# PE warm-up matmuls at the start of the projection phase: a mix of bf16 and float32r forms, narrow column widths and half-row tiles over two PSUM banks

A Trainium2 kernel in Tile, reviewed for correctness before it was run.

## The reference

~~~python
import jax, jax.numpy as jnp
from jax import lax
import numpy as np
D_MODEL = 1024
BATCH = 1
SEQ = 128
DEPTH = 1
DEC_BATCH = 1
DEC_SEQ = 1024
PAST_LEN = 128
GRID_W = 64
HEAD_DIM = 64
N_HEADS_A = 8
N_KV_A = 2
N_HEADS_B = 8
N_KV_B = 2
WIDTH_A = N_HEADS_A * HEAD_DIM
WIDTH_B = N_HEADS_B * HEAD_DIM
MIX_WIDTH = WIDTH_A + WIDTH_B
KV_W_A = N_KV_A * HEAD_DIM
KV_W_B = N_KV_B * HEAD_DIM
SPLIT_SIZES = (WIDTH_A, KV_W_A, KV_W_A, WIDTH_A, WIDTH_B, KV_W_B, KV_W_B, WIDTH_B)
SPLIT_IDX = tuple(int(v) for v in np.cumsum(SPLIT_SIZES)[:-1])
IN_WIDTH = int(sum(SPLIT_SIZES))
Q_BLOCK = 128
WINDOW = 128
ROPE_THETA = 10000.0
EPS = 1e-6
NEG_INF = -1e30
kernel_name = "hybrid_parallel_gqa_window_diffusion_step"
def rmsnorm(x, gain):
    xf = x.astype(jnp.float32)
    y = xf * lax.rsqrt(jnp.mean(xf * xf, axis=-1, keepdims=True) + EPS)
    return (y * gain.astype(jnp.float32)).astype(x.dtype)
def modulation(cond, w_mod, b_mod):
    m = (jax.nn.silu(cond) @ w_mod + b_mod)[..., None, :]
    shift, scale, gate = jnp.split(m, 3, axis=-1)
    return shift, scale, gate
def axial_rope(n_tokens):
    rows = n_tokens // GRID_W
    row = jnp.repeat(jnp.arange(rows, dtype=jnp.float32), GRID_W)
    col = jnp.tile(jnp.arange(GRID_W, dtype=jnp.float32), rows)
    n_freq = HEAD_DIM // 4
    inv = ROPE_THETA ** (-jnp.arange(n_freq, dtype=jnp.float32) / n_freq)
    ar = row[:, None] * inv[None, :]
    ac = col[:, None] * inv[None, :]
    ang = jnp.concatenate([ar, ar, ac, ac], axis=-1)
    return jnp.cos(ang)[:, None, :], jnp.sin(ang)[:, None, :]
def apply_rope(x, cos, sin):
    xf = x.astype(jnp.float32)
    r1, r2, c1, c2 = jnp.split(xf, 4, axis=-1)
    rot = jnp.concatenate([-r2, r1, -c2, c1], axis=-1)
    return (xf * cos + rot * sin).astype(x.dtype)
def project(h, w_in, qn_a, kn_a, qn_b, kn_b):
    b, t, _ = h.shape
    p = h @ w_in
    q_a, k_a, v_a, g_a, q_b, k_b, v_b, g_b = jnp.split(p, SPLIT_IDX, axis=-1)
    q_a = rmsnorm(q_a.reshape(b, t, N_HEADS_A, HEAD_DIM), qn_a)
    k_a = rmsnorm(k_a.reshape(b, t, N_KV_A, HEAD_DIM), kn_a)
    v_a = v_a.reshape(b, t, N_KV_A, HEAD_DIM)
    q_b = rmsnorm(q_b.reshape(b, t, N_HEADS_B, HEAD_DIM), qn_b)
    k_b = rmsnorm(k_b.reshape(b, t, N_KV_B, HEAD_DIM), kn_b)
    v_b = v_b.reshape(b, t, N_KV_B, HEAD_DIM)
    return q_a, k_a, v_a, g_a, q_b, k_b, v_b, g_b
def sink_column(sink, kv, shape_prefix):
    s = sink.astype(jnp.float32).reshape(kv, -1)[:, :, None, None]
    return jnp.broadcast_to(s, shape_prefix + (1,))
def gqa_dense(q, k, v, sink=None):
    b, t, h, d = q.shape
    kv = k.shape[2]
    qg = q.reshape(b, t, kv, h // kv, d)
    s = jnp.einsum('btkgd,bskd->bkgts', qg, k).astype(jnp.float32) * (d ** -0.5)
    if sink is not None:
        s = jnp.concatenate([sink_column(sink, kv, s.shape[:-1]), s], axis=-1)
        p = jax.nn.softmax(s, axis=-1)[..., 1:]
    else:
        p = jax.nn.softmax(s, axis=-1)
    o = jnp.einsum('bkgts,bskd->btkgd', p.astype(v.dtype), v)
    return o.reshape(b, t, h * d)
def global_attn_latent(q, k_lat, v_lat, k_ctx, v_ctx):
    b, n, h, d = q.shape
    kv = k_lat.shape[2]
    g = h // kv
    k_all = jnp.concatenate([k_ctx, k_lat], axis=1)
    v_all = jnp.concatenate([v_ctx, v_lat], axis=1)
    nb = n // Q_BLOCK
    qb = q.reshape(b, nb, Q_BLOCK, kv, g, d).transpose(1, 0, 2, 3, 4, 5)
    def one_block(qblk):
        s = jnp.einsum('bqkgd,bskd->bkgqs', qblk, k_all).astype(jnp.float32) * (d ** -0.5)
        p = jax.nn.softmax(s, axis=-1).astype(v_all.dtype)
        return jnp.einsum('bkgqs,bskd->bqkgd', p, v_all)
    o = lax.map(one_block, qb)
    return o.transpose(1, 0, 2, 3, 4, 5).reshape(b, n, h * d)
def window_attn_latent(q, k_lat, v_lat, k_ctx, v_ctx, sink):
    b, n, h, d = q.shape
    kv = k_lat.shape[2]
    g = h // kv
    nb = n // Q_BLOCK
    pad = ((0, 0), (Q_BLOCK, Q_BLOCK), (0, 0), (0, 0))
    kp = jnp.pad(k_lat, pad).reshape(b, nb + 2, Q_BLOCK, kv, d)
    vp = jnp.pad(v_lat, pad).reshape(b, nb + 2, Q_BLOCK, kv, d)
    kband = jnp.concatenate([kp[:, :-2], kp[:, 1:-1], kp[:, 2:]], axis=2)
    vband = jnp.concatenate([vp[:, :-2], vp[:, 1:-1], vp[:, 2:]], axis=2)
    qb = q.reshape(b, nb, Q_BLOCK, kv, g, d)
    scale = d ** -0.5
    s_band = jnp.einsum('bnqkgd,bnskd->bnkgqs', qb, kband).astype(jnp.float32) * scale
    qpos = jnp.arange(Q_BLOCK)[:, None]
    kpos = jnp.arange(3 * Q_BLOCK)[None, :] - Q_BLOCK
    rel = kpos - qpos
    abs_j = (jnp.arange(nb) * Q_BLOCK)[:, None, None] + kpos[None]
    valid = (jnp.abs(rel)[None] <= WINDOW) & (abs_j >= 0) & (abs_j < n)
    s_band = jnp.where(valid[None, :, None, None], s_band, NEG_INF)
    s_ctx = jnp.einsum('bnqkgd,bskd->bnkgqs', qb, k_ctx).astype(jnp.float32) * scale
    n_ctx = k_ctx.shape[1]
    s = jnp.concatenate([sink_column(sink, kv, s_ctx.shape[:-1]), s_ctx, s_band], axis=-1)
    p = jax.nn.softmax(s, axis=-1).astype(v_lat.dtype)
    p_ctx = p[..., 1:1 + n_ctx]
    p_band = p[..., 1 + n_ctx:]
    o = (jnp.einsum('bnkgqs,bskd->bnqkgd', p_ctx, v_ctx)
         + jnp.einsum('bnkgqs,bnskd->bnqkgd', p_band, vband))
    return o.reshape(b, n, h * d)
def merge_out(o_a, g_a, o_b, g_b, w_out):
    return jnp.concatenate([o_a * jax.nn.silu(g_a), o_b * jax.nn.silu(g_b)], axis=-1) @ w_out
def setup_inputs(seed: int = 0) -> dict:
    key = jax.random.key(seed)
    ks = jax.random.split(key, 20)
    f32 = jnp.float32
    nrm = lambda k, shape, s: jax.random.normal(k, shape, f32) * s
    return {
        "x_prompt": nrm(ks[0], (BATCH, SEQ, D_MODEL), 1.0),
        "x_sample": nrm(ks[1], (DEC_BATCH, DEC_SEQ, D_MODEL), 1.0),
        "cache_k_a": nrm(ks[2], (DEC_BATCH, DEPTH, PAST_LEN, N_KV_A, HEAD_DIM), 1.0),
        "cache_v_a": nrm(ks[3], (DEC_BATCH, DEPTH, PAST_LEN, N_KV_A, HEAD_DIM), 1.0),
        "cache_k_b": nrm(ks[4], (DEC_BATCH, DEPTH, PAST_LEN, N_KV_B, HEAD_DIM), 1.0),
        "cache_v_b": nrm(ks[5], (DEC_BATCH, DEPTH, PAST_LEN, N_KV_B, HEAD_DIM), 1.0),
        "c": nrm(ks[6], (DEC_BATCH, D_MODEL), 1.0),
        "c_ctx": nrm(ks[7], (D_MODEL,), 1.0),
        "w_mod": nrm(ks[8], (DEPTH, D_MODEL, 3 * D_MODEL), 0.02),
        "b_mod": nrm(ks[9], (DEPTH, 3 * D_MODEL), 0.02),
        "norm_gain": 1.0 + nrm(ks[10], (DEPTH, D_MODEL), 0.02),
        "w_in": nrm(ks[11], (DEPTH, D_MODEL, IN_WIDTH), D_MODEL ** -0.5),
        "qn_a": 1.0 + nrm(ks[12], (DEPTH, HEAD_DIM), 0.02),
        "kn_a": 1.0 + nrm(ks[13], (DEPTH, HEAD_DIM), 0.02),
        "qn_b": 1.0 + nrm(ks[14], (DEPTH, HEAD_DIM), 0.02),
        "kn_b": 1.0 + nrm(ks[15], (DEPTH, HEAD_DIM), 0.02),
        "sink_b": nrm(ks[16], (DEPTH, N_HEADS_B), 0.5),
        "w_out": nrm(ks[17], (DEPTH, MIX_WIDTH, D_MODEL), MIX_WIDTH ** -0.5),
    }
def reference(x_prompt, x_sample, cache_k_a, cache_v_a, cache_k_b, cache_v_b, c, c_ctx,
              w_mod, b_mod, norm_gain, w_in, qn_a, kn_a, qn_b, kn_b, sink_b, w_out):
    n_lat = x_sample.shape[1]
    cos, sin = axial_rope(n_lat)
    xp = x_prompt
    xs = x_sample
    new_k_a, new_v_a, new_k_b, new_v_b = [], [], [], []
    for l in range(DEPTH):
        shift, scale, gate = modulation(c_ctx, w_mod[l], b_mod[l])
        h = rmsnorm(xp, norm_gain[l]) * (1.0 + scale) + shift
        q_a, k_a, v_a, g_a, q_b, k_b, v_b, g_b = project(h, w_in[l], qn_a[l], kn_a[l], qn_b[l], kn_b[l])
        o_a = gqa_dense(q_a, k_a, v_a)
        o_b = gqa_dense(q_b, k_b, v_b, sink_b[l])
        xp = xp + gate * merge_out(o_a, g_a, o_b, g_b, w_out[l])
        new_k_a.append(k_a)
        new_v_a.append(v_a)
        new_k_b.append(k_b)
        new_v_b.append(v_b)
        shift, scale, gate = modulation(c, w_mod[l], b_mod[l])
        h = rmsnorm(xs, norm_gain[l]) * (1.0 + scale) + shift
        q_a, k_a, v_a, g_a, q_b, k_b, v_b, g_b = project(h, w_in[l], qn_a[l], kn_a[l], qn_b[l], kn_b[l])
        q_a = apply_rope(q_a, cos, sin)
        k_a = apply_rope(k_a, cos, sin)
        q_b = apply_rope(q_b, cos, sin)
        k_b = apply_rope(k_b, cos, sin)
        o_a = global_attn_latent(q_a, k_a, v_a, cache_k_a[:, l], cache_v_a[:, l])
        o_b = window_attn_latent(q_b, k_b, v_b, cache_k_b[:, l], cache_v_b[:, l], sink_b[l])
        xs = xs + gate * merge_out(o_a, g_a, o_b, g_b, w_out[l])
    nk_a = jnp.stack(new_k_a, axis=1)
    nv_a = jnp.stack(new_v_a, axis=1)
    nk_b = jnp.stack(new_k_b, axis=1)
    nv_b = jnp.stack(new_v_b, axis=1)
    return (xp, xs, nk_a, nv_a, nk_b, nv_b)
_drawn_inputs = setup_inputs
def setup_inputs(seed=0):
    import zlib
    import numpy as np
    out = dict(_drawn_inputs(seed))
    spreads = {}
    factors = {'cache_k_a': 8.0,
     'cache_v_a': 8.0,
     'cache_k_b': 7.668,
     'cache_v_b': 6.31,
     'norm_gain': 3.059,
     'qn_a': 8.0,
     'kn_a': 2.791,
     'qn_b': 8.0,
     'kn_b': 3.039,
     'sink_b': 8.0}
    for name, (base, spread) in spreads.items():
        noise = np.random.default_rng([zlib.crc32(name.encode()), seed]).standard_normal(out[name].shape)
        drawn = base * np.exp(spread * noise) if base else spread * noise
        out[name] = __import__('jax').numpy.asarray(drawn.astype(out[name].dtype))
    for name, factor in factors.items():
        out[name] = (out[name] * factor).astype(out[name].dtype)
    return out
~~~

## The kernel before

This version passed the check below.

Parts that the change does not touch are left out, as marked.

~~~python
from contextlib import ExitStack
import numpy as np
import concourse.bass as bass
import concourse.tile as tile
from concourse import mybir
from concourse._compat import with_exitstack
F32 = mybir.dt.float32
F32R = mybir.dt.float32r
BF16 = mybir.dt.bfloat16
AF = mybir.ActivationFunctionType
ALU = mybir.AluOpType
AX = mybir.AxisListType
PSUM = bass.MemoryType.PSUM
DRAM = bass.MemoryType.DRAM
P = 128
D = 1024
KT = D // P
HD = 64
NT = 9
TOK = NT * P
NL = 8
GRID_W = 64
THETA = 10000.0
EPS = 1e-6
NEG = -1e30
CQ = {0: 0, 1: 1280}
CG = {0: 768, 1: 2048}
CKV = {0: 512, 1: 1792}
WRAW = 3
PROMPT_AT = 32
KS = (4, 5, 0, 1, 6, 7, 2, 3)
PL_DVE = (4,)
LAG = 2
LEAD = 4
EARLY = (0, 2)
LOADED = 4
NAT_AT = (0, 1, 2, 3)
NAT_FIRST = (0, 1, 2, 3)
MX_AT = (-4, -3, -2, -2, -1, 4, 5, 5, 7, 7, 8, 8)
MX_FIRST = (0, 1, 2, 3, 3, 4, 4, 5, 6, 7, 7, 8)
MX_LEAD = 4
LAST_END = (1, 3, 5, 7)
SPLIT_LAG = 2
LATE = (6, 6, 6, 6)
LATE_PUT = 9
LATE_LAG = 1
WO_POOL = (3, 12, 15)
WO_DVE = (13,)
WO_LOW = (14,)
MX_STEPS = 56
WO_LATE = {12: 9, 13: 10, 11: 21, 15: 21, 14: 24}
WO_STEPS = ((0, 4, 4), (1, 5, 5), (2, 6), (3, 7), (4, 8, 6), (5, 9), (6, 11), (7, 12, 10), (8, 12), (9, 13), (10, 14))
TURN = 3
QUERY_AT = (0, 2, 3, 6)
PAD = 2
X_FROM = 2
SECOND_FROM = 5
LOADS = (1, 2, "m", 3, 4, "w", "m", "w", "m", 5, 6)
WARM = (16, 1, 5)
FULL = 1
MROWS_ACT = (7,)
SOON = 8
TURNED = ((), (), (), (0,), (1, 2), (3,), (4, 5), (6, 7), (), ())
BEHIND = ((), (), (), (), (0,), (1, 2), (3,), (4, 5), (6,), (7,))
WIDE = 5
LOADLEAD = 5
OUTRATE = 2.0
POOL_LO = ("gb",)
NOG = 5
PES = 15
SPLIT = 10
GATE_LATE = 2
ENDS = ((1, 3, 5), (1, 2, 3, 6))
QTS = 5
PROMPT_LEAD = 4
PROMPT_PV = "CCAC"
PROMPT_PL = ()
LOW_DVE = (-2, -1)
PROMPT_EX = (1, 2)
PROMPT_RATE = 4
HELD = 2
END_RATE = 2.5
EX_AT = (2, 2, 5)
ROWS_AT = (1, 1, 4, 6)
KV_ORDER = [0] + list(range(1, NT))
GATE_AT = (3, 7)
QUERY_LAST = (0, 1, 3, 5)
CACHE_AT = 8
VC_AT = 4
ONES_AT = 19
KEY_AT = (1, 3, 4)
KEY_TURN = (0, 3)
KEY_LAST = (0, 4)
AHEAD = 3
THIRDS = [(0, 512), (512, 768), (768, TOK)]
GROUP = (1, 2, 4)
def place(t):
    return (t - 1) % NT
def in_order(tc, engines=None):
    last = {}
    for ins in tc.nc.cur_bb.bb.instructions:
        e = ins.engine
        if engines is not None and e not in engines:
            continue
        if e in last:
            tc.add_manual_dep(ins, last[e].name,
                              mybir.DependencyInfo(mybir.DependencyClass.NoSync, mybir.DependencyReason.DATA),
                              reason="in_order")
        last[e] = ins
@with_exitstack
def hybrid_step(ctx, tc, x_prompt, x_sample, cache_k_a, cache_v_a, cache_k_b, cache_v_b,
# ... lines 112 to 118 left out
    dram = ctx.enter_context(tc.tile_pool(name="dram", bufs=1, space=DRAM))
    q_dram = [[dram.tile([P, 1024], F32, name=f"qd{t}_{m}") for m in range(2)] for t in range(NT)]
    g_dram = dram.tile([16 * HD, TOK], F32, name="gd")
    gate_row = dram.tile([2, D], F32, name="gate_row")
    gate_part = dram.tile([4, 2, 2, D // 2], F32, name="gate_part")
    r_dram = [dram.tile([4, P], F32, name=f"rd{i}") for i in range(2 * NL)]
# ... lines 125 to 132 left out
    ps = ctx.enter_context(tc.tile_pool(name="ps", bufs=1, space=PSUM))
    BANKS = {"A": 2, "B": 2, "C": 2, "D": 1, "E": 1}
    turn = {"mm": 0, "tr": 0}
    mm_tags = ["BAAB"]
    def bank(tag, name):
        return ps.tile([P, 512], F32, tag=tag, name=name, bufs=BANKS[tag])
# ... lines 139 to 144 left out
    cst = ctx.enter_context(tc.tile_pool(name="cst", bufs=1))
    ident_r = cst.tile([P, P], F32R, name="ident_r")
    ident_b = cst.tile([P, P], BF16, name="ident_b")
    few = ctx.enter_context(tc.tile_pool(name="few", bufs=1, side="right"))
    sink = few.tile([P, 8], F32, name="sink")
    nsink = few.tile([P, 8], F32, name="nsink")
    mhalf = few.tile([P, 8], F32, name="mhalf")
    nc.vector.memset(mhalf, -0.5)
    m_nat = [few.tile([P, 4], F32R, name=f"m_nat{i}") for i in range(2)]
    diag = few.tile([4, 4], F32, name="diag")
    few.tile([P, 8], F32, name="pad0")
    def rsqrt_mean(pool, ss, n, width, name):
        ms = pool.tile([P, width], F32, tag="ms", name=f"ms_{name}")
        nc.vector.tensor_scalar(ms, ss, 1.0 / n, EPS, op0=ALU.mult, op1=ALU.add)
        r = pool.tile([P, width], F32, tag="rs", name=f"rs_{name}")
# ... lines 160 to 162 left out
    hp = ctx.enter_context(tc.tile_pool(name="hT", bufs=1))
    h_tile = {}
    for i, (a, b) in enumerate(THIRDS):
        for lo in range(2):
            for c in range(0, KT, GROUP[i]):
                h_tile[lo, i, c] = hp.tile([P, GROUP[i], b - a], F32R, tag=f"h{lo}{i}{c}", name=f"h{lo}_{i}_{c}")
# ... lines 169 to 171 left out
    def third(ts):
        for i, (a, b) in enumerate(THIRDS):
            if a <= ts.start and ts.stop <= b:
                return i, slice(ts.start - a, ts.stop - a)
    sm = p1.enter_context(tc.tile_pool(name="sm", bufs=1))
    gain4 = sm.tile([P, 4, HD], F32, name="gain4")
    gsw4 = sm.tile([P, 4, HD], F32, name="gsw4")
    a_mod = sm.tile([P, KT, 2], F32, name="a_mod")
    b_col = sm.tile([P, KT, 2], F32, name="b_col")
    silc = sm.tile([P, 16], F32, name="silc")
    sm.tile([P, 16], F32, name="pad1")
    wrp = p1.enter_context(tc.tile_pool(name="wr", bufs=WRAW))
    wp = p1.enter_context(tc.tile_pool(name="w", bufs=8))
    class Weights:
# ... lines 186 to 188 left out
        def load(self):
# ... lines 190 to 193 left out
            raw = pool.tile([P, 512], F32, tag="raw", name=f"raw{self.tag}_{k}", bufs=bufs)
# ... lines 195 to 204 left out
        def high(self):
            k = len(self.hi)
            h = wp.tile([P, 512], F32R, tag="whi", name=f"whi{self.tag}_{k}")
            l = wp.tile([P, 512], F32R, tag="wlo", name=f"wlo{self.tag}_{k}")
# ... lines 209 to 216 left out
    W_QA = Weights([(CQ[0], 512)], "qa")
    W_QB = Weights([(CQ[1], 512)], "qb")
    W_GA = Weights([(CG[0], 512)], "ga")
    W_KV = Weights([(CKV[0], 256), (CKV[1], 256)], "kv")
    W_GB = Weights([(CG[1], 512)], "gb")
    def project(out, w, t, k):
        i, tok = third(slice(P * place(t), P * place(t) + P))
        nc.tensor.matmul(out, h_at(0, i, k, tok), w.hi[k], start=(k == 0), stop=False)
        nc.tensor.matmul(out, h_at(0, i, k, tok), w.lo[k], start=False, stop=False)
        nc.tensor.matmul(out, h_at(1, i, k, tok), w.hi[k], start=False, stop=(k == KT - 1))
    def gate_products(out, w, ch, ts, k, first=True, last=True, part=None):
        cs = slice(P * ch, P * ch + P)
        if part != 1:
            gate_high(out, w, cs, ts, k, first)
        if part != 0:
            i, to = third(ts)
            nc.tensor.matmul(out, w.hi[k][:, cs], h_at(1, i, k, to), start=False, stop=(k == KT - 1 and last))
    def gate_high(out, w, cs, ts, k, first):
        i, to = third(ts)
        nc.tensor.matmul(out, w.hi[k][:, cs], h_at(0, i, k, to), start=(k == 0 and first), stop=False)
        nc.tensor.matmul(out, w.lo[k][:, cs], h_at(0, i, k, to), start=False, stop=False)
    beside = [0.0, 0.0, []]
    def block(out, mm, nxt, end):
# ... lines 240 to 264 left out
    def gates(w, m, nxt, thirds, left=0):
        pieces = [(ch, slice(a, b)) for a, b in thirds for ch in range(4)]
        pieces = pieces[: len(pieces) - left]
        for ch, ts in pieces:
# ... lines 269 to 272 left out
    FIRST = [1, 2, 3, 4, 5, 6]
    with tc.tile_pool(name="st", bufs=2, side="right") as st:
        ident = st.tile([P, P], F32, name="ident", bufs=1)
        nc.sync.dma_start(ident, k_ident)
        nc.vector.tensor_copy(ident_r, ident)
        nc.vector.tensor_copy(ident_b, ident)
        nc.gpsimd.tensor_copy(diag, ident[0:4, 0:4])
        colt = st.tile([P, 48], F32, name="colt", bufs=1)
        nc.sync.dma_start(colt, cols)
        st.tile([P, 16], F32, name="pad3", bufs=1)
        wm = []
        def load_wm(j):
            w = st.tile([P, KT, 2, P], F32, tag="wm", name=f"wm{j}", bufs=3)
# ... lines 286 to 288 left out
        bsc1 = st.tile([P, 8], F32, name="bsc1", bufs=1)
        st.tile([P, 24], F32, name="pad4", bufs=1)
        nc.vector.tensor_scalar(bsc1, colt[:, 32:40], 1.0, None, op0=ALU.add)
        sil2 = silc.rearrange("p (c k) -> p k c", c=2)
        sil32 = st.tile([P, KT, 32], F32, name="sil32", bufs=1)
# ... lines 294 to 296 left out
        def modulate_rows(j):
            pm = pmod[j] = bank_tr(f"pm{j}")
            for k in range(KT):
                a = 32 * (k % 4)
                nc.tensor.matmul(pm[a : a + 32, 0:256], sil32[:, k, :], wm[j][:, k].rearrange("p s n -> p (s n)"),
                                 start=(k < 4), stop=(k >= 4), tile_position=(0, a))
            mrows[j] = st.tile([P, 256], F32, tag="mrows", name=f"mrows{j}")
            (nc.scalar.copy if j in MROWS_ACT else nc.vector.tensor_copy)(mrows[j], pm[:, 0:256])
        def modulate(j):
            pm = pmod.pop(j)[:, 256:512]
            for s in range(2):
                cs = slice(P * s, P * s + P)
                nc.tensor.transpose(pm[:, cs], mrows[j][:, cs], ident)
            m4 = st.tile([P, 2, 2], F32, tag="m4", name=f"m4_{j}")
            nc.vector.tensor_reduce(m4, pm.rearrange("p (s g c) -> p s c g", s=2, c=32)[:, :, 0:2, :], axis=AX.X,
                                    op=ALU.add)
            nc.vector.tensor_scalar(a_mod[:, j, :], m4[:, 0], bsc1[:, j : j + 1], colt[:, 16 + j : 17 + j],
                                    op0=ALU.add, op1=ALU.mult)
            nc.vector.tensor_scalar(b_col[:, j, :], m4[:, 1], colt[:, 24 + j : 25 + j], None, op0=ALU.add)
        xn = {}
        def load_x(t):
            xn[t] = st.tile([P, D], F32, name=f"xn{t}", bufs=1)
            nc.sync.dma_start(xn[t], x_tile[t])
        rx = {}
        def scaled(t, cols=slice(0, D), eng=nc.vector):
            x = xn[t][:, cols]
            if eng is nc.scalar:
                eng.activation(x, x, AF.Copy, scale=rx[t])
            else:
                eng.tensor_scalar(x, x, rx[t], None, op0=ALU.mult)
        def norm(t, halves=False):
            n = D // 2 if halves else D
            sq = st.tile([P, D], BF16, tag="sq", name=f"sq{t}", bufs=1)
            ss = st.tile([P, 2], F32, tag="ss", name=f"ss{t}")
            nc.scalar.activation(sq[:, :n], xn[t][:, :n], AF.Square, accum_out=ss[:, 0:1])
            ms = st.tile([P, 1], F32, tag="ms", name=f"msx{t}")
            if halves:
                nc.vector.tensor_tensor_reduce(sq[:, n:], xn[t][:, n:], xn[t][:, n:], 1.0 / D, EPS, op0=ALU.mult,
                                               op1=ALU.add, accum_out=ss[:, 1:2])
                nc.gpsimd.tensor_scalar(ms, ss[:, 0:1], 1.0 / D, ss[:, 1:2], op0=ALU.mult, op1=ALU.add)
            else:
                nc.gpsimd.tensor_scalar(ms, ss[:, 0:1], 1.0 / D, EPS, op0=ALU.mult, op1=ALU.add)
            r = st.tile([P, 1], F32, tag="rs", name=f"rsx{t}", bufs=4)
            nc.gpsimd.tensor_tensor(r, ms, mhalf[:, 0:1], op=ALU.pow)
            rx[t] = r
        def turned(px, j, t0, n):
            for i in range(n):
                nc.tensor.transpose(px[:, P * i : P * i + P], xn[t0 + i][:, P * j : P * j + P], ident)
        def transposed(j, t0, n, cond, px=None):
            if px is None:
                px = bank_tr(f"px{j}_{t0}")
                turned(px, j, t0, n)
            w = P * n
            dst = slice(P * place(t0), P * place(t0) + w)
            hf = st.tile([P, 512], F32, tag="hf", name=f"hf{j}_{t0}", bufs=3)
            nc.scalar.activation(hf[:, :w], px[:, :w], AF.Identity,
                                 scale=a_mod[:, j, cond : cond + 1], bias=b_col[:, j, cond : cond + 1])
            step = w if third(dst) else 2 * P
            for o in range(0, w, step):
                i, to = third(slice(dst.start + o, dst.start + o + step))
                nc.vector.tensor_copy(h_at(0, i, j, to), hf[:, o : o + step])
                nc.gpsimd.tensor_tensor(h_at(1, i, j, to), hf[:, o : o + step], h_at(0, i, j, to), op=ALU.subtract)
        for step in LOADS:
            load_x(step) if step in FIRST else W_GA.load() if step == "w" else load_wm(len(wm))
        def warm(n):
            for _ in range(n):
                nc.tensor.matmul(small[0], ident_b, ident_b.unsqueeze(1).to_broadcast([P, 4, P]), start=True, stop=True)
        rest = [7, 8, 0]
        second = [(j, 7, 2, 0) for j in range(WIDE)] + [(j, 0, 1, 1) for j in range(KT)]
        big = [bank("AABB"[ch], f"pg0_{ch}_f") for ch in range(4)]
        small = [bank("C", f"pg0_{ch}_s") for ch in (0, 2)]
        def first_gates(ch, k, part=None):
            gate_products(big[ch], W_GA, ch, slice(0, 512), k, part=part)
        def first_half(half, *parts):
            i, to = third(slice(256 * half, 256 * half + 256))
            for p in parts:
                for ch in range(4):
                    w = (W_GA.lo if p == 1 else W_GA.hi)[0][:, P * ch : P * ch + P]
                    nc.tensor.matmul(big[ch][:, to], w, h_at(p == 2, i, 0, to), start=(half == 0 and p == 0),
                                     stop=False)
        def next_gates(ch, k):
            o = 256 * (ch % 2)
            gate_products(small[ch // 2][:, o : o + 256], W_GA, ch, slice(512, 768), k, ch % 2 == 0, ch % 2 == 1)
        def more():
            ready = [x for x in second if x[0] <= j]
            if ready and j >= SECOND_FROM:
                second.remove(ready[0])
                transposed(*ready[0])
        for j in range(KT + 2):
            if j == 0:
                for t in (1, 2):
                    norm(t)
                    scaled(t)
                warm(WARM[0])
                modulate_rows(0)
                turned(small[1], 0, 1, 2)
                warm(WARM[1])
                modulate(0)
                warm(WARM[2])
                norm(3)
                norm(4, True)
                scaled(3, slice(0, 2 * P))
                transposed(0, 1, 2, 0, small[1])
                hi = W_GA.high()
                scaled(4, slice(0, 2 * P), nc.scalar)
                W_GA.low(*hi)
                first_half(0, 0)
                transposed(0, 3, 2, 0)
                modulate_rows(1)
                first_half(0, 1, 2)
                load_wm(3)
                continue
            if j == 1:
                modulate(1)
                W_GA.split()
                transposed(1, 1, 4, 0)
                first_half(1, 0, 1, 2)
                scaled(3, slice(2 * P, D))
                scaled(4, slice(2 * P, D), nc.scalar)
                load_wm(4)
                norm(5)
# ... lines 418 to 460 left out
            if j == KT:
                sg_tile.append(lambda n: st.tile([P, 512], F32, tag="sg", name=n, bufs=3))
                for ch in range(FULL):
                    put_gates(big[ch], 0, ch, slice(0, 512), nc.sync)
            if KT - 2 <= j < KT:
                raw = st.tile([P, KT, 2, P], F32, tag="wm", name=f"raw_qa{j}", bufs=3).rearrange(
# ... lines 467 to 473 left out
        for ch in range(FULL, 4):
            later(ch - FULL + 1, lambda ch=ch: put_gates(big[ch], 0, ch, slice(0, 512)))
        for i in range(2):
            later(4 + i, lambda i=i: put_pair(small[i], 2 * i))
        for _ in gates(W_GA, 0, W_QA, THIRDS[2:]):
            pass
        tick()
        mm_tags[0] = "CAABBC"
        for i, g in enumerate((qn_a, kn_a, qn_b, kn_b)):
            nc.scalar.dma_start(gain4[:, i, :], g.to_broadcast([P, HD]))
        for i in (0, 2):
            nc.vector.tensor_scalar(gain4[:, i, :], gain4[:, i, :], 0.125, None, op0=ALU.mult)
# ... lines 486 to 488 left out
        nc.vector.tensor_copy(gw[:, :, 1, :], gv[:, :, 0, :])
        nc.scalar.dma_start(sink, sink_b.to_broadcast([P, 8]))
        nc.vector.tensor_scalar(nsink, sink, -1.0, None, op0=ALU.mult)
    def rope_products(pool, qn, nh, tab_c, tab_s, t, name, bufs=2):
        cb = tab_c[:, t - 1, :].unsqueeze(1).to_broadcast([P, nh, HD])
        ra = pool.tile([P, nh, HD], F32, tag="ra", name=f"ra_{name}", bufs=bufs)
        nc.vector.tensor_tensor(ra, qn, cb, op=ALU.mult)
        rb = pool.tile([P, nh, HD], F32, tag="rb", name=f"rb_{name}", bufs=bufs)
# ... lines 497 to 499 left out
        for s in range(2):
            nc.vector.tensor_tensor(rv[:, :, :, s, :], qv[:, :, :, 1 - s, :],
                                    sv[:, :, s, :].unsqueeze(1).to_broadcast([P, nh, 2, 16]), op=ALU.mult)
        return ra, rb
    def rope_tables(pool, which, wait):
        out = []
        for n, src, g in (("tcos", k_cos, gain4), ("tsin", k_sin, gsw4)):
            tab = pool.tile([P, NL, HD], F32, name=f"{n}{which}", bufs=1)
            nc.sync.dma_start(tab, src)
            later(wait, lambda tab=tab, g=g: nc.vector.tensor_tensor(
                tab, tab, g[:, which, :].unsqueeze(1).to_broadcast([P, NL, HD]), op=ALU.mult))
            out.append(tab)
        return out
    with tc.tile_pool(name="qt", bufs=2, side="right") as qt:
        for w in (W_QB, W_KV):
            w.pools = [(qt, KT)] * KT
        sil32 = qt.tile([P, KT, 32], F32, name="sil32g", bufs=1)
# ... lines 517 to 519 left out
        parts4 = qt.tile([16, 4, 2, 64], F32, name="parts4", bufs=1)
        bias = qt.tile([16, 2, 64], F32, name="bias", bufs=1)
# ... lines 522 to 537 left out
        def gate_rows(n):
            pg = bank_mm(f"pgate{n}")
            for k in range(KT):
                a = 32 * (k % 4)
                nc.tensor.matmul(pg[a : a + 32], sil32[:, k, :], wg[2 * n + k // 4][:, k % 4, :],
                                 start=(k < 4), stop=(k >= 4), tile_position=(0, a))
            grow = qt.tile([P, 512], F32, tag="grow", name=f"grow{n}", bufs=1)
# ... lines 545 to 549 left out
        def load_wg(i):
            n, b = divmod(i, 2)
            wg.append(qt.tile([P, 4, 512], F32, tag="wg", name=f"wg{i}"))
            nc.sync.dma_start(wg[i], w_mod_g[512 * b : 512 * b + 512, 512 * n : 512 * n + 512].rearrange(
                "(k p) n -> p k n", p=P))
        def query(pq, m, t, tabs, n=1):
# ... lines 556 to 558 left out
            def squares():
                sq = qt.tile([P, 8, HD], F32, tag="sq", name=f"sq{nm}")
                nc.scalar.activation(sq, pqv, AF.Square)
                ss = qt.tile([P, 8], F32, tag="ss", name=f"ss{nm}")
                nc.vector.tensor_reduce(ss, sq, axis=AX.X, op=ALU.add)
                v["r"] = rsqrt_mean(qt, ss, HD, 8, nm)
            def scale():
                qn = qt.tile([P, 8, HD], F32, tag="qn", name=f"qn{nm}")
                nc.vector.tensor_tensor(qn, pqv, v["r"].unsqueeze(2).to_broadcast([P, 8, HD]), op=ALU.mult)
                v["qn"] = qn
                if t:
                    v["rot"] = rope_products(qt, qn, 8, *tabs[m], t, nm)
            def rotated():
                qf = qt.tile([P, 4, 2, HD], F32, tag="qf", name=f"qf{nm}", bufs=3)
# ... lines 573 to 576 left out
                else:
                    nc.vector.tensor_tensor(
                        out, pair(v["qn"]), gain4[:, 2 * m, :].unsqueeze(1).unsqueeze(1).to_broadcast([P, 2, 4, HD]),
                        op=ALU.mult)
                v["qf"] = qf
            def turned():
                ptq = bank_tr(f"pt{nm}")
                for h in range(4):
                    nc.tensor.transpose(ptq[:, P * h : P * h + P], v["qf"][:, h].rearrange("p g d -> p (g d)"),
                                        ident_r.bitcast(F32))
                qo = [qt.tile([P, 512], F32R, tag=f"qo{i}", name=f"qo{i}{nm}") for i in range(2)]
                nc.scalar.copy(qo[0], ptq)
# ... lines 589 to 618 left out
        vc = wrp.tile([P, 512], F32, tag="raw", name="vc")[:, 0:256].rearrange("p (m g d) -> p m g d", m=2, g=2)
# ... lines 620 to 629 left out
    kv = ctx.enter_context(tc.tile_pool(name="kv", bufs=1, side="right"))
    kha = kv.tile([P, 2, 9, P], F32R, name="kha")
    kla = kv.tile([68, 2, 9, P], F32R, name="kla")
    khb = kv.tile([P, 2, 12, P], F32R, name="khb")
    klb = kv.tile([P, 2, 12, P], F32R, name="klb")
    khp = kv.tile([P, 4, P], F32R, name="khp")
    klp = kv.tile([P, 4, P], F32R, name="klp")
    v_all = kv.tile([P, 2, 20, HD], F32, name="v_all")
    ones = kv.tile([P, HD], F32, name="ones")
    nc.gpsimd.memset(ones, 1.0)
    POS = [0, 2, 3, 5, 6, 8, 9, 11]
    def window(t):
        return (0 if t == 1 else POS[t - 2]), (12 if t == NL else POS[t] + 1)
    with tc.tile_pool(name="kt", bufs=2) as kt:
        W_GB.pools[WRAW : WRAW + 2] = [(kt, 2)] * 2
        sg_tile.append(lambda n: kt.tile([P, 512], F32, tag="kh", name=n))
        some = ident_r.bitcast(F32)[64:68].unsqueeze(1)
        for out, n in ((kla[64:68].rearrange("p g b n -> p (g b) n"), 18), (klp[64:68, 0:2], 2)):
            later(ONES_AT, lambda out=out, n=n: nc.vector.tensor_scalar(
                out, some.to_broadcast([4, n, P]), 0.0, 1.0, op0=ALU.mult, op1=ALU.add))
        tabs = []
        for n, src in (("kcos", k_cos), ("ksin", k_sin)):
            tabs.append(kt.tile([P, NL, HD], F32, name=n, bufs=1))
            nc.sync.dma_start(tabs[-1], src)
        def put_keys(kf, blk, idx, nm, n):
            v = {}
            def twice():
                k2 = kt.tile([P, 4, 2, HD], F32, tag="kh", name=f"k2{nm}")
                nc.scalar.copy(k2, kf.unsqueeze(2).to_broadcast([P, 4, 2, HD]))
                v["k2"] = k2
            def turned():
                pt = bank_tr(f"pt{nm}")
                for i in range(4):
                    nc.tensor.transpose(pt[:, P * i : P * i + P], v["k2"][:, i].rearrange("p a d -> p (a d)"),
                                        ident_r.bitcast(F32))
                p4 = pt.rearrange("p (i n) -> p i n", n=P)
                if blk < 0:
                    nc.scalar.copy(khp, p4)
                    low = [(klp[0:64, 0:2], p4[0:64, 0:2], khp[0:64, 0:2]), (klp[:, 2:4], p4[:, 2:4], khp[:, 2:4])]
                else:
                    nc.scalar.copy(kha[:, :, blk, :], p4[:, 0:2])
                    low = [(kla[0:64, :, blk, :], p4[0:64, 0:2], kha[0:64, :, blk, :])]
                    if blk == 0:
                        for g in range(2):
                            four = p4[:, 2 + g].unsqueeze(1).to_broadcast([P, 4, P])
                            nc.scalar.copy(khb[:, g, 1::3, :], four)
                            low.append((klb[:, g, 1::3, :], four, khb[:, g, 1::3, :]))
                    else:
                        at = POS[blk - 1]
# ... lines 679 to 686 left out
        def key(pk, t, idx):
# ... lines 688 to 690 left out
            def squares():
                sq = kt.tile([P, 2, 2, HD], F32, tag="sq", name=f"sq{nm}", bufs=1)
                nc.scalar.activation(sq, pkv[:, :, 0], AF.Square)
                ss = kt.tile([P, 4], F32, tag="ss", name=f"ss{nm}")
# ... lines 695 to 697 left out
                if t == 0:
                    vn = kt.tile([P, 4, HD], F32, tag="kf", name="vn").rearrange("p (m g) d -> p m g d", m=2)
# ... lines 700 to 702 left out
            def scale():
                kn = kt.tile([P, 4, HD], F32, tag="kn", name=f"kn{nm}", bufs=1)
# ... lines 705 to 712 left out
            def final():
                kf = kt.tile([P, 4, HD], F32, tag="kf", name=f"kf{nm}")
# ... lines 715 to 740 left out
        later(1, lambda: sg_tile.append(lambda n: wrp.tile([P, 512], F32, tag="raw", name=n)))
# ... lines 742 to 744 left out
    qs = ctx.enter_context(tc.tile_pool(name="qs", bufs=2, side="right"))
    qs.tile([P, 8], F32, name="pad2", bufs=1)
    qp = ctx.enter_context(tc.tile_pool(name="qp", bufs=2, side="right"))
    ogp = ctx.enter_context(tc.tile_pool(name="ogp", bufs=NOG, side="right"))
    late_w = [[ogp.tile([P, 2, P], F32R, tag=n, name=f"late_{n}{k}") for k in range(KT // 2)] for n in ("ogh", "ogl")]
# ... lines 750 to 754 left out
    NU = len(units)
# ... lines 756 to 758 left out
    def u_load(i):
        t, m, g = units[i]
        more = i % QTS > 3
        qt_ = (qp2[0] if more else qp).tile([P, 512], F32R, tag="qt", name=f"qt{i}", bufs=QTS - 4 if more else 4)
        nc.sync.dma_start(qt_.bitcast(F32), q_dram[t][m][:, 512 * g : 512 * g + 512])
        qtile[i] = qt_
    def max_items(i):
        t, m, g = units[i]
        out = []
        def item(h, b):
            if h == 0 and b == 0:
                mxtile[i] = qs.tile([P, 4, 3], F32, tag="mx", name=f"mx{i}", bufs=3)
# ... lines 771 to 773 left out
            if t == 0:
                for h in range(4):
                    hs = slice(P * h, P * h + P)
                    nc.tensor.matmul(pm[:, hs], qtile[i][:, hs], khp[:, g, :], start=True, stop=True)
                nc.vector.tensor_reduce(mx[:, :, 0], pm.rearrange("p (h n) -> p h n", h=4), axis=AX.X, op=ALU.max)
            else:
                nc.tensor.matmul(pm[:, 0:384], lhs, kha[:, g, 3 * b : 3 * b + 3, :], start=True, stop=True)
                nc.vector.tensor_reduce(mx[:, h, b : b + 1], pm[:, 0:384], axis=AX.X, op=ALU.max)
        def finish():
            qb_ = qp.tile([68, 512], F32R, tag="qb", name=f"qb{i}", bufs=2)
# ... lines 784 to 787 left out
            if t > 0:
                m4 = qs.tile([P, 4], F32, tag="m4", name=f"m4{i}", bufs=3)
# ... lines 790 to 794 left out
        def transpose():
            pt = bank("A", f"ptm{i}")
            nc.tensor.transpose(pt[0:4, 0:P].bitcast(F32R), m_nat[i // 2 % 2], ident_r)
            nc.vector.tensor_tensor(qbtile[i][64:68, :].rearrange("p (h n) -> p h n", h=4),
                                    pt[0:4, 0:P].unsqueeze(1).to_broadcast([4, 4, P]),
                                    diag.unsqueeze(2).to_broadcast([4, 4, P]), op=ALU.mult)
        for h in range(4 if t else 1):
            for b in range(3 if t > 0 else 1):
                out.append(lambda h=h, b=b: item(h, b))
        return out, finish
    def weight_items(i):
        t, m, g = units[i]
        v = {}
        def small(name):
            return qs.tile([P, 4], F32, tag=name, name=f"{name}{i}")
        def first(n):
            if t:
                penat[i] = qp2[0].tile([P, 4, 512], F32, tag="pen", name=f"pen{i}")[:, :, 0:n]
            else:
                penat[i] = w3.tile([P, 512], F32, tag="pe", name=f"pen{i}", bufs=PES).rearrange(
                    "p (h n) -> p h n", h=4)
            for x in ("nm", "sum", "ex", "inv"):
                v[x] = small(x)
        def exp(h, s, scale):
            nc.scalar.activation(penat[i][:, h], s, AF.Exp, bias=v["nm"][:, h : h + 1], scale=scale,
                                 accum_out=v["sum"][:, h : h + 1])
        def item(h):
# ... lines 822 to 826 left out
            s = bank("A", f"sn{i}_{h}")[:, 0:n]
            nc.tensor.matmul(s, lhs, khb[:, g, p0:p1_, :], start=True, stop=False)
            nc.tensor.matmul(s, lhs, klb[:, g, p0:p1_, :], start=False, stop=True)
            m0 = P if t == 1 else 0
            nc.vector.tensor_tensor_reduce(s, s, mask[:, m0 : m0 + n], -1.0, nsink[:, 4 * g + h : 4 * g + h + 1],
                                           op0=ALU.add, op1=ALU.min, accum_out=v["nm"][:, h : h + 1])
            later(1, lambda: exp(h, s, -1.0))
        def prompt():
            first(P)
            s = bank("A", f"sn{i}")
            for h in range(4):
                hs = slice(P * h, P * h + P)
                nc.tensor.matmul(s[:, hs], qtile[i][:, hs], khp[:, 2 + g, :], start=True, stop=False)
                nc.tensor.matmul(s[:, hs], qtile[i][:, hs], klp[:, 2 + g, :], start=False, stop=True)
            mx = small("mx4")
            nc.vector.tensor_reduce(mx, s.rearrange("p (h n) -> p h n", h=4), axis=AX.X, op=ALU.max)
            nc.vector.scalar_tensor_tensor(v["nm"], mx, -1.0, nsink[:, 4 * g : 4 * g + 4], op0=ALU.mult, op1=ALU.min)
# ... lines 844 to 859 left out
        def divide():
            nc.vector.reciprocal(v["inv"], v["sum"])
            if t == 0:
                nc.vector.tensor_tensor(penat[i], penat[i], v["inv"].unsqueeze(2).to_broadcast([P, 4, P]), op=ALU.mult)
                return
            later(ROWS_AT[0], turned)
# ... lines 866 to 868 left out
        def turned():
            v["pt"] = bank("A", f"pti{i}")[0:4, 0:P]
            nc.tensor.transpose(v["pt"], v["inv"], ident_r.bitcast(F32))
        def put():
            iv = spare[0][0:4, 512 : 512 + P]
            nc.scalar.copy(iv, v["pt"])
            nc.sync.dma_start(r_dram[i // 2], iv)
        def rows():
            v["rows"] = spare[0][:, 512:768].rearrange("p (c n) -> p c n", c=2)
            for s in range(2):
                nc.sync.dma_start(v["rows"][HD * s : HD * s + HD],
                                  r_dram[i // 2].rearrange("(c s) n -> s c n", s=2)[s : s + 1].to_broadcast([HD, 2, P]))
        return ([lambda h=h: item(h) for h in range(4)] if t else [prompt]), finish
    wo_raw, wo_parts, wo_big = {}, {}, {}
    STAGE = {0: (1, 0, 7), 1: (0, 0, 7), 2: (1, 0, 6), 3: (0, 0, 6), 4: (1, 0, 7), 5: (0, 0, 7), 6: (1, 0, 7),
             7: (0, 1, 6), 8: (1, 1, 6), 9: (1, 1, 4), 10: (0, 1, 6)}
    def h_slot(lo, i, c, name):
        t = hp.tile([P, GROUP[i], THIRDS[i][1] - THIRDS[i][0]], F32R, tag=f"h{lo}{i}{c}", name=name)
        return t.rearrange("p k n -> p (k n)")
    def load_wo(i, pool=None):
# ... lines 889 to 891 left out
        else:
            wo_raw[i] = pool.tile([P, 512], F32, tag="yt", name=f"wraw{i}")
# ... lines 894 to 903 left out
    def split_wo(i):
# ... lines 905 to 907 left out
        if i in WO_POOL:
            nc.gpsimd.tensor_copy(hi, raw)
        elif i in WO_DVE:
            nc.vector.tensor_copy(hi, raw)
        else:
            nc.scalar.copy(hi, raw)
        (nc.vector if i in WO_LOW else nc.gpsimd).tensor_tensor(lo, raw, hi, op=ALU.subtract)
    mask = qp.tile([P, 512], BF16, name="mask", bufs=1)
    mask32 = wrp.tile([P, 512], F32, tag="raw", name="mask32")
# ... lines 917 to 942 left out
    w3 = ctx.enter_context(tc.tile_pool(name="w3", bufs=4, side="right"))
    qp2.append(ctx.enter_context(tc.tile_pool(name="qp2", bufs=1, side="right")))
    w2 = ctx.enter_context(tc.tile_pool(name="w2", bufs=2, side="right"))
    late_pg = bank("E", "pg1_late")[:, 0 : TOK - THIRDS[2][0]]
    late_to = slice(0, TOK - THIRDS[2][0])
    def late_product(n):
        k, p = divmod(n, 3)
        nc.tensor.matmul(late_pg, late_w[p == 1][k // 2][:, k % 2], h_at(p == 2, 2, k, late_to), start=(n == 0),
                         stop=(n == 3 * KT - 1))
    def late_put():
# ... lines 953 to 968 left out
    def load_adaln():
        for n in range(2):
            nc.sync.dma_start(gate[n], gate_row[0:1, 512 * n : 512 * n + 512].to_broadcast([P, 512]))
    def blocks(t, m, g):
        if t == 0:
# ... lines 974 to 978 left out
        at = {p: b + 1 for b, p in enumerate(POS)}
        return [(p - p0, v_all[:, 1, 2 * at.get(p, 0) + g]) for p in range(p0, p1_)]
    pvb, og = {}, {}
    nsl = [0]
    outq, held = [], [0]
    def load_gate(i):
        if i < NU:
            t, m, g = units[i]
            sgl[i] = w2.tile([P, 2, P], F32, tag="sgl", name=f"sgl{i}", bufs=4)
# ... lines 988 to 991 left out
    def scores(i, b, blk):
        t, m, g = units[i]
        s = bank("B", f"st{i}_{b}")
        pe = w3.tile([P, 512], F32, tag="pe", name=f"pe{i}_{b}", bufs=PES)
        if m == 1:
            o = P * blk[0]
            for h in range(4):
                nc.tensor.transpose(s[:, P * h : P * h + P], penat[i][:, h, o : o + P], ident_r.bitcast(F32))
            nc.scalar.copy(pe, s)
            return pe
        kh, kl = blk[0]
        nc.tensor.matmul(s, kh, qtile[i], start=True, stop=False)
        nc.tensor.matmul(s, kl, qbtile[i], start=False, stop=True)
        nc.scalar.activation(pe, s, AF.Exp)
        if b == 0:
            acc[i] = pe
        else:
            first = acc[i]
            if b == 1:
                acc[i] = w3.tile([P, 512], F32, tag="acc", name=f"acc{i}", bufs=2)
            nc.gpsimd.tensor_tensor(acc[i], first, pe, op=ALU.add)
        return pe
    def values(i, made, first, last):
# ... lines 1015 to 1018 left out
        def product(o, lhs, rhs, start, stop):
            r = rhs.rearrange("p (c s n) -> p c s n", s=2, n=P)
            for s in range(2):
                nc.tensor.matmul(pv[HD * s : HD * s + HD, o : o + 256].rearrange("p (c n) -> p c n", c=2), lhs,
                                 r[:, :, s, :], start=start, stop=stop)
        n = len(made)
# ... lines 1025 to 1028 left out
        if m == 0:
            product(256, ones, acc.pop(i), False, True)
        v = {}
        def inverse():
            if m == 1:
                return
            v["rs"] = w2.tile([P, 256], F32, tag="rs", name=f"rs{i}")
            nc.scalar.activation(v["rs"], pv[:, 256:512], AF.Ln)
            nc.scalar.activation(v["rs"], v["rs"], AF.Exp, scale=-1.0)
        def gated():
            o = 768 + 256 * (i % 4)
            of = spare[0][:, o : o + 256] if i % 4 < 3 else w2.tile([P, 256], F32, tag="of", name=f"of{i}", bufs=1)
# ... lines 1041 to 1048 left out
        def parts():
# ... lines 1050 to 1052 left out
            oh = ogp.tile([P, 2, P], F32R, tag="ogh", name=f"ogh{i}")
            ol = ogp.tile([P, 2, P], F32R, tag="ogl", name=f"ogl{i}")
# ... lines 1055 to 1063 left out
    def load_sum(t, n):
        hs = slice(512 * n, 512 * n + 512)
        yt[n] = w2.tile([P, 512], F32, tag="yt", name=f"yt{t}_{n}")
        nc.sync.dma_start(yt[n], x_tile[t][:, hs])
        gt[n] = gate[n]
        if t == 0:
            gt[n] = w3.tile([P, 512], F32, tag="pe", name=f"gt{n}", bufs=PES)
            nc.sync.dma_start(gt[n], gate_row[1:2, hs].to_broadcast([P, 512]))
    def out_items(t, g):
        last = t == units[-1][0]
        pieces = ((0, 512, "D"), (512, 768, "E"), (768, 1024, "C")) if last else ((0, 512, "D"), (512, 1024, "E"))
        def mm(c, k, p):
            a, b, tag = pieces[c]
            n = a // 512
            q = slice(a - 512 * n, b - 512 * n)
            if k == KS[0] and p == 0:
                po[c] = bank(tag, f"po{t}_{c}")[:, 0 : b - a]
# ... lines 1081 to 1084 left out
            x, lo = ((oh, 0), (oh, 1), (ol, 0))[p]
            nc.tensor.matmul(po[c], x, wo_parts[KT * n + k][lo][:, q], start=(k == KS[0] and p == 0),
                             stop=(k == KS[-1] and p == 2))
            if b == D and k % 2 == 1 and p == 2:
# ... lines 1089 to 1131 left out
    for s in range(len(slots) + LAG + ENDS[1][3]):
        tick()
        if s < len(slots) and slots[s]:
            i, b, last, blk = slots[s]
            live.setdefault(i, []).append((blk, scores(i, b, blk)))
            if last and units[i][1] == 1:
                ready[s + LAG] = [(i - 1, True, True), (i, True, True)]
            elif units[i][1] == 0 and b == SPLIT - 1 and units[i][0]:
                ready[s + LAG] = [(i, True, False)]
        for n, at in WO_LATE.items():
            if s == at:
                load_wo(n, w2)
                later(3, lambda n=n: split_wo(n))
        for f in due.get(s, ()):
            f()
        for _ in range(LATE[s] if s < len(LATE) else 0):
# ... lines 1148 to 1185 left out
_INS = ["x_prompt", "x_sample", "cache_k_a", "cache_v_a", "cache_k_b", "cache_v_b", "cols", "w_mod_ss", "w_mod_g",
        "b_mod", "w_in", "qn_a", "kn_a", "qn_b", "kn_b", "sink_b", "w_out"]
_OUTS = [((1, 128, 1024), "float32"), ((1, 1024, 1024), "float32")] + [((1, 1, 128, 2, 64), "float32")] * 4
def kernel(**inputs):
# ... lines 1190 to 1199 left out
    for name, a in given.items():
        a = _np.ascontiguousarray(a)
        arrays[f"in_{name}_dram"] = a
        args.append(nc.dram_tensor(f"in_{name}_dram", a.shape, _mybir.dt.from_np(a.dtype), kind="ExternalInput").ap())
    for i, (shape, dtype) in enumerate(_OUTS):
        dt = _mybir.dt.from_np(_np.dtype(dtype))
        args.append(nc.dram_tensor(f"out_{i}_dram", shape, dt, kind="ExternalOutput").ap())
# ... lines 1207 to 1211 left out
~~~

## The change

The tensor engine starts at its half-rate clock, so the kernel issues throwaway identity matmuls while the first loads and norms are under way. This change replaces the uniform bf16 warm-ups by a per-call recipe, `WARM_FORMS`. A recipe mixes bf16 products, full float32r products, narrower float32r products of 64 or 32 output partitions, and pairs of 64-row products that sit in the two halves of the array. Each half-row product of a pair writes its own bank, so the two can overlap. The aim is to fill the idle time before the first real gate products more exactly.

~~~diff
--- before.py
+++ after.py
@@ -56,8 +56,9 @@
 X_FROM = 2
 SECOND_FROM = 5
 LOADS = (1, 2, "m", 3, 4, "w", "m", "w", "m", 5, 6)
 WARM = (16, 1, 5)
+WARM_FORMS = {16: "bbbbbbbbb" + "rrrhhqqrr", 5: "r" + "010101" + "rr" + "01" + "rr" + "01" + "r"}
 FULL = 1
 MROWS_ACT = (7,)
 SOON = 8
 TURNED = ((), (), (), (0,), (1, 2), (3,), (4, 5), (6, 7), (), ())
@@ -358,10 +359,19 @@
                 nc.gpsimd.tensor_tensor(h_at(1, i, j, to), hf[:, o : o + step], h_at(0, i, j, to), op=ALU.subtract)
         for step in LOADS:
             load_x(step) if step in FIRST else W_GA.load() if step == "w" else load_wm(len(wm))
         def warm(n):
-            for _ in range(n):
-                nc.tensor.matmul(small[0], ident_b, ident_b.unsqueeze(1).to_broadcast([P, 4, P]), start=True, stop=True)
+            four = ident_r.unsqueeze(1).to_broadcast([P, 4, P])
+            for f in WARM_FORMS.get(n, "b" * n):
+                if f == "b":
+                    nc.tensor.matmul(small[0], ident_b, ident_b.unsqueeze(1).to_broadcast([P, 4, P]), start=True,
+                                     stop=True)
+                elif f in "01":
+                    r = slice(64 * int(f), 64 * int(f) + 64)
+                    nc.tensor.matmul(small[int(f)], ident_r[r], four[r], start=True, stop=True)
+                else:
+                    m = {"r": 128, "h": 64, "q": 32}[f]
+                    nc.tensor.matmul(small[0][0:m], ident_r[:, 0:m], four, start=True, stop=True)
         rest = [7, 8, 0]
         second = [(j, 7, 2, 0) for j in range(WIDE)] + [(j, 0, 1, 1) for j in range(KT)]
         big = [bank("AABB"[ch], f"pg0_{ch}_f") for ch in range(4)]
         small = [bank("C", f"pg0_{ch}_s") for ch in (0, 2)]
~~~

## The check

The check is the build for the chip, then a run in the instruction-level simulator with its race detector on. The run must end, and the outputs must be finite and agree with the reference within bounds. The ways it can end:

A. it passes
B. a data race: two accesses to the same memory (SBUF, PSUM or DRAM) that nothing orders, a PSUM bank conflict among them
C. a semaphore race: a wait that different increments can meet, or an increment or clear that is not ordered with a wait and can change what the wait sees
D. deadlock or hang: instructions wait on each other for ever, whether the build finds the cycle, the simulator stops, or the run times out
E. NaN or inf turns up in an output or on the way
F. wrong values: finite, but they differ from the reference by more than the check allows
G. a read of memory that was never written or still holds another tile's data, or an access out of bounds
H. the build refuses the kernel: no space, an operand or instruction that the hardware rules do not allow, or a check of the builder such as low-precision accumulation
I. the chip stops the program with an error

## The review, before the run

**Call sites.** `WARM = (16, 1, 5)`, so `warm(16)` issues 18 matmuls (9 bf16, then `rrrhhqqrr`). `warm(1)` has no recipe and falls back to one `b`. `warm(5)` issues 16: `r`, three `01` pairs, `rr`, `01`, `rr`, `01`, `r`. All earlier warm-ups wrote only `small[0]`. The new form `0` writes `small[0]` and form `1` writes `small[1]`.

**small[1], the place that deserves the least trust.** In the `j == 0` trip the program order is:
- `turned(small[1], 0, 1, 2)` transposes feature chunk 0 of token tiles 1 and 2 into columns 0:256 of `small[1]`.
- `warm(WARM[1])` is one `b`, into `small[0]` only.
- `modulate(0)` produces the `a_mod` and `b_col` columns that the evacuation needs.
- `warm(WARM[2])` contains five `1` forms: `nc.tensor.matmul(small[int(f)], ident_r[r], four[r], start=True, stop=True)`.
- `transposed(0, 1, 2, 0, small[1])` skips `turned`, because `px` is given, and its activation reads `px[:, :w]` with w = 256.

`small[1]` is therefore live from `turned` to that activation, and the `1` forms fall inside that span. Each writes the whole 128 x 512 bank with `start=True`. By the Trainium skill's page "PSUM — Partial Sum Buffer", such a matmul overwrites its output instead of accumulating. Nothing transposes tiles 1 and 2 of chunk 0 again afterwards.

What remains is `ident[64:128].T @ four[64:128]`: zero on partitions 0..63, and on partitions 64..127 a one at column p of each 128-column block. The activation computes `a_mod * that + b_col` in place of `a_mod * xn.T + b_col`. So `h_at(0/1, 0, 0, 0:256)` is finite and wrong for 128 of 1024 features of the first 256 latent tokens.

Tile does not prevent this. It orders transposes, then warm-up, then activation, which is the order written. The accesses are properly ordered, so the race detector has nothing to report.

**Size of the error.** One eighth of the contraction is replaced for two of eight latent tiles, roughly a third of a projection's norm (sqrt(1/8) ≈ 0.35). It enters q, k, v and gates of those tokens. The global branch reads their keys and values from every latent query, so `xs` is affected beyond those 256 rows. The kernel carries high/low splits to stay near fp32, so no reasonable bound should absorb this. The prompt tile and the four cache outputs come from tile 0, which is untouched.

**Checked and found safe.**
- `small[0]`: before `next_gates` only warm-ups write it, and nobody reads their results. `next_gates` opens with a start on the even channel, clearing the bank's bits, so partial `h`/`q` writes leave no harm.
- `ident_r`: `nc.vector.tensor_copy(ident_r, ident)` writes it earlier, and that dependency is tracked.
- Shapes: K is 128 or 64 on both operands; M is 128, 64 or 32 and matches the `small[0][0:m]` rows; N is 4 * 128 = 512, one bank.
- Pairs `01`: row groups 0 and 64 write different banks, so two row tiles do not meet in one bank. An `r` next to them uses all rows.
- Slots: no new tile and no new tag, hence no new slot wait or semaphore cycle.
- NaN: identity products are finite, and `a_mod` and `b_col` are unchanged.

**Doubtful but likely accepted.** A float32r matmul with operands at partitions 64..127 and no explicit `tile_position`, and float32r with 32 or 64 columns, could meet a builder rule. Starts at 0 and 64 match the 32-row grid, and other matmuls here leave the position to be derived (`pv[HD * s : ...]`). A broadcast float32r moving operand has the same form as the bf16 one already used.

Chances: A 4%, B 3%, C 1%, D 1%, E 1%, F 82%, G 1%, H 6%, I 1%.

Forecast: F.

## The result

The version gave wrong values.

~~~text
output 0 (1, 128, 1024): relative error 3.712e-06 (under 2e-2 is asked for); farthest at (0, 42, 383): 0.30595558881759644 for 0.3061026930809021
output 1 (1, 1024, 1024): relative error 4.511e-01 (under 2e-2 is asked for); farthest at (0, 208, 849): -2.1973283290863037 for -57.004634857177734
output 2 (1, 1, 128, 2, 64): relative error 5.109e-07 (under 2e-2 is asked for); farthest at (0, 0, 99, 1, 1): -4.903204441070557 for -4.903197288513184
output 3 (1, 1, 128, 2, 64): relative error 5.367e-07 (under 2e-2 is asked for); farthest at (0, 0, 8, 0, 56): 9.668410301208496 for 9.668399810791016
output 4 (1, 1, 128, 2, 64): relative error 5.006e-07 (under 2e-2 is asked for); farthest at (0, 0, 87, 0, 5): -6.74602746963501 for -6.746018409729004
output 5 (1, 1, 128, 2, 64): relative error 5.458e-07 (under 2e-2 is asked for); farthest at (0, 0, 88, 0, 1): 6.177326679229736 for 6.177336692810059
~~~

## Why

The fault is a live PSUM bank used as a dump for throwaway products. In the `j == 0` trip the code runs in this order:

1. `turned(small[1], 0, 1, 2)` puts the transposed chunk 0 of token tiles 1 and 2 into columns 0:256 of `small[1]`.
2. `warm(WARM[1])` is `warm(1)`. It has no recipe, so it issues one `b`, into `small[0]`.
3. `modulate(0)` fills the `a_mod` and `b_col` columns for chunk 0.
4. `warm(WARM[2])` is `warm(5)`. Its recipe `"r" + "010101" + "rr" + "01" + "rr" + "01" + "r"` has 16 letters, five of them `1`.
5. `transposed(0, 1, 2, 0, small[1])` gets `px`, so it skips `turned` and reads `px[:, :w]` with w = 256.

Each `1` executes `nc.tensor.matmul(small[int(f)], ident_r[r], four[r], start=True, stop=True)` with `int(f)` = 1. It covers all 128 partitions and 512 columns and overwrites them. Step 5 then reads the product of the identity's lower 64 rows with themselves. That is zero on partitions 0 to 63, and on partition p of 64 to 127 a one at column p of each 128-column block.

So 128 of the 1024 features of the first 256 latent tokens become `b_col`, plus `a_mod` at a few places. The values are finite and their accesses are ordered as written, so only the comparison can notice.

The result fits. Output 1 has relative error 4.511e-01 against a bound of 2e-2. Its farthest element is token 208, which lies in tile 2. Output 0 and outputs 2 to 5, which depend on the prompt tile, stay at 3.712e-06 and near 5e-07. Tile 0 is transposed later, by the `(j, 0, 1, 1)` entries of `second`, without `small[1]` being passed in.

No repair is shown. A small one is to move `turned(small[1], 0, 1, 2)` from before `warm(WARM[1])` to after `warm(WARM[2])` (not run). The transposes then overwrite the warm-up output, and nothing writes `small[1]` between them and the activation. That cures the cause, at the price of delaying two transposes. Dropping the `1` letters from the recipe would cure it too (not run), but gives up the overlap of the pairs.

Pointing both halves at `small[0]` is no good repair. The Trainium skill's PSUM page says that two TensorE writes from different row tiles into one bank and quadrant collide when they happen at the same time, which is what the pairs are meant to do.

The forms `b`, `r`, `h`, `q` and `0` write only `small[0]`, and no line shown reads their results. The recipe for 16 contains no `1` and runs before the transposes. None of these explains the result.

The evidence does not include intermediate values or a run with the line moved. It does not show how the 4.511e-01 divides between the damaged tokens and the other queries that attend to their keys and values. It also cannot exclude a second, smaller fault in output 1.

## On a chip

It would do the same harm on a chip: the `1` warm-ups come after the transposes in the tensor engine's program, and a matmul with `start=True` overwrites its output. This rests on the code's order and on the Trainium skill's page "TensorE: Matmul & The Clock Gate", which says matmuls complete in program order; no chip run is shown.

## The review in hindsight

The review named both the cause and the letter. The deciding step was to list the `j == 0` calls in order and mark the span in which `small[1]` holds data: "`small[1]` is therefore live from `turned` to that activation, and the `1` forms fall inside that span." It then closed the escape routes by noting that `transposed` skips `turned` when `px` is given, and that Tile would keep this order because it is the order written.

It also predicted which outputs would stay right, and the result bears that out: output 1 alone is wrong.

One small flaw: "before `next_gates` only warm-ups write it" is stated as fact about `small[0]`, though part of the loop is left out above. The shown `j == 0` branch supports it only for that trip. The forecast did not depend on it.

## What to carry to other kernels

When throwaway work is given a new destination, mark for that buffer the span from each real write to its last read, and see whether any call of the throwaway routine falls inside it. A buffer that was safe as a dump says nothing about its neighbour in the same list. A dependency tracker keeps an overwrite in the order written, so clobbered data can show up as finite wrong values with no race reported, as it did here.
